# A change to a kernel

A Trainium2 kernel in raw Bass. Each change is traced through the code before it is run; then its result is given, and at the end why.

## The inputs

From the reference program:

~~~python
D_MODEL = 1024
BATCH = 1
SEQ = 512
DEPTH = 2
CHUNK = 64
Q_BLOCK = 128
N_MIXERS = 2
N_CONV_LAYERS = (DEPTH + 1) // 2
N_ATTN_LAYERS = DEPTH // 2
CONV_WIDTH = 31
N_HEADS = 8
HEAD_DIM = D_MODEL // N_HEADS // 2
V_DIM = 2 * HEAD_DIM
N_GROUPS = 4
EXPERTS_PER_GROUP = 8
N_EXPERTS = N_GROUPS * EXPERTS_PER_GROUP
TOP_K = 2
D_EXPERT = D_MODEL // 2
ROW_BLOCK = 256
EPS = 1e-6
kernel_name = "hybrid_conv_diffattn_hmoe"
_drawn_inputs = setup_inputs
def setup_inputs(seed: int = 0) -> dict:
    key = jax.random.key(seed)
    ks = iter(jax.random.split(key, 32))
    f32 = jnp.float32
    def nrm(shape, scale):
        return jax.random.normal(next(ks), shape, f32) * scale
    def gain(shape):
        return 1.0 + nrm(shape, 0.02)
    D, NC, NA = D_MODEL, N_CONV_LAYERS, N_ATTN_LAYERS
    return {
        "x": nrm((BATCH, SEQ, D), 1.0),
        "norm1_g": gain((DEPTH, D)),
        "norm2_g": gain((DEPTH, D)),
        "conv_w_in": nrm((NC, D, 2 * D), D ** -0.5),
        "conv_b_in": nrm((NC, 2 * D), 0.02),
        "conv_dw": nrm((NC, CONV_WIDTH, D), CONV_WIDTH ** -0.5),
        "conv_dw_b": nrm((NC, D), 0.02),
        "conv_ln_g": gain((NC, D)),
        "conv_ln_b": nrm((NC, D), 0.02),
        "conv_w_out": nrm((NC, D, D), D ** -0.5),
        "conv_b_out": nrm((NC, D), 0.02),
        "attn_w_qkv": nrm((NA, D, 3 * D), D ** -0.5),
        "attn_q_g": gain((NA, HEAD_DIM)),
        "attn_k_g": gain((NA, HEAD_DIM)),
        "attn_lq1": nrm((NA, HEAD_DIM), 0.1),
        "attn_lk1": nrm((NA, HEAD_DIM), 0.1),
        "attn_lq2": nrm((NA, HEAD_DIM), 0.1),
        "attn_lk2": nrm((NA, HEAD_DIM), 0.1),
        "attn_subln_g": gain((NA, V_DIM)),
        "attn_w_o": nrm((NA, D, D), D ** -0.5),
        "moe_w_grp": nrm((DEPTH, D, N_GROUPS), D ** -0.5),
        "moe_b_grp": nrm((DEPTH, N_GROUPS), 0.01),
        "moe_w_exp": nrm((DEPTH, D, N_EXPERTS), D ** -0.5),
        "moe_b_exp": nrm((DEPTH, N_EXPERTS), 0.01),
        "moe_w1": nrm((DEPTH, N_EXPERTS, D, D_EXPERT), D ** -0.5),
        "moe_w3": nrm((DEPTH, N_EXPERTS, D, D_EXPERT), D ** -0.5),
        "moe_w2": nrm((DEPTH, N_EXPERTS, D_EXPERT, D), D_EXPERT ** -0.5),
    }
def setup_inputs(seed=0):
    import zlib
    import numpy as np
    out = dict(_drawn_inputs(seed))
    spreads = {}
    factors = {'attn_q_g': 4.045,
     'attn_k_g': 3.078,
     'attn_lq1': 5.234,
     'attn_subln_g': 2.832,
     'moe_b_grp': 8.0,
     'moe_b_exp': 3.95}
    for name, (base, spread) in spreads.items():
        noise = np.random.default_rng([zlib.crc32(name.encode()), seed]).standard_normal(out[name].shape)
        drawn = base * np.exp(spread * noise) if base else spread * noise
        out[name] = __import__('jax').numpy.asarray(drawn.astype(out[name].dtype))
    for name, factor in factors.items():
        out[name] = (out[name] * factor).astype(out[name].dtype)
    return out
~~~

## The kernel

This version passes the check below. Parts that the changes do not touch are left out, as marked.

~~~python
import math
from contextlib import ExitStack
import concourse.bass as bass
from concourse import mybir
F32 = mybir.dt.float32
F16 = mybir.dt.float16
BF16 = mybir.dt.bfloat16
I32 = mybir.dt.int32
ALU = mybir.AluOpType
ACT = mybir.ActivationFunctionType
AX = mybir.AxisListType
P = 128
D = 1024
T = 512
NT = T // P
NC = D // P
EPS = 1e-6
TAPS = 31
TAP_BUFS = 3
# ... lines 20 to 22 left out
HEADS = 8
HEAD_DIM = 64
# ... lines 25 to 27 left out
EXPERTS = GROUPS * PER_GROUP
D_EXPERT = 512
ROUTES = GROUPS + EXPERTS
SLOTS = 64
ASSIGN = 2 * T
OVER = (ASSIGN - 1) // (SLOTS + 1)
TILES = EXPERTS + OVER
# ... lines 35 to 39 left out
LAYERS = 2
# ... lines 41 to 45 left out
def trunk(nc, x, norm1_g, norm2_g, conv_w_in, conv_b_in, conv_dw, conv_dw_b, conv_ln_g, conv_ln_b,
# ... lines 47 to 50 left out
    def sb(name, shape, dt=F32):
        return ctx.enter_context(nc.sbuf_tensor(name, shape, dt))
    def sem(name):
        return ctx.enter_context(nc.semaphore(name))
    with ctx:
        x_res = sb("x_res", [P, NT, D])
        hT = sb("hT", [P, NC, T])
# ... lines 58 to 60 left out
        area3 = sb("area3", [P, UNIT])
        scratch = sb("scratch", [P, 5632])
        ident = sb("ident", [P, P])
        ones = sb("ones", [P, P])
        halves = sb("halves", [P, P])
        iota_slot = sb("iota_slot", [P, P])
        iota_tile = sb("iota_tile", [P, TILES])
        iota_exp = sb("iota_exp", [P, EXPERTS])
        steps = sb("steps", [P, STEPS])
        step_count = sb("step_count", [P, 2 * NT])
        token2 = sb("token2", [P, 2, NT])
        assign2 = sb("assign2", [P, 2, NT])
        far_in = sb("far_in", [P, 1])
        far_out = sb("far_out", [P, 1])
        eps = sb("eps", [P, 1])
        mask_row = sb("mask_row", [1, P], BF16)
# ... lines 77 to 82 stand in the diff
        chan = sb("chan", [P, NC, TAPS + 5])
        qk_g = sb("qk_g", [P, 2])
        sub_g = sb("sub_g", [P, 1])
        lam_in = sb("lam_in", [P, 4, HEAD_DIM])
        small = sb("small", [P, 64])
        gates = sb("gates", [P, 2, NT])
        gain_sb = sb("gain_sb", [P, LAYERS, NC])
        ctl = sb("ctl", [1, 1 + OVER], I32)
        rows_in = sb("rows_in", [P, TILES], I32)
        rows_out = sb("rows_out", [P, TILES], I32)
        at_in = sb("at_in", [P, 2], I32)
        at_out = sb("at_out", [P, 2], I32)
        banks2 = [ctx.enter_context(nc.psum_tensor(f"banks{2 * i}_{2 * i + 1}", [P, 2, 512], F32)) for i in range(4)]
        bank = [banks2[i // 2][:, i % 2, :] for i in range(8)]
        xn_dram = [nc.dram_tensor(f"xn_dram{l}", [2 * T, D // 2], F32, kind="Internal").ap() for l in range(LAYERS)]
        y_dram = [nc.dram_tensor(f"y_dram{l}", [2 * ASSIGN, D // 2], F32, kind="Internal").ap() for l in range(LAYERS)]
        def small_at(a, n=1):
            return small[:, a:a + n]
        ssq, std, rstd = small_at(0, NT), small_at(4, NT), small_at(8, NT)
# ... lines 102 to 107 left out
        act_chain = sem("act_chain")
        pool_chain = sem("pool_chain")
        ssq_done, std_done, xn_done = sem("ssq_done"), sem("std_done"), sem("xn_done")
        rstd_done = sem("rstd_done")
        xt_ready, xt_taken = sem("xt_ready"), sem("xt_taken")
        x_done = sem("x_done")
        chan_ready, chan_taken = sem("chan_ready"), sem("chan_taken")
        glu_ready, gate_done, u_done = sem("glu_ready"), sem("gate_done"), sem("u_done")
        tap_made, tap_added, conv_done, sq_done = sem("tap_made"), sem("tap_added"), sem("conv_done"), sem("sq_done")
        diag_done, pe_taps_done, ln_rs, ln_wide = sem("diag_done"), sem("pe_taps_done"), sem("ln_rs"), sem("ln_wide")
        stats_ready, ln_var, ln_std, ln_x, ln_done = sem("stats_ready"), sem("ln_var"), sem("ln_std"), sem("ln_x"), sem("ln_done")
        bias_loaded, bias_added = sem("bias_loaded"), sem("bias_added")
        mix_ready, mix_taken = sem("mix_ready"), sem("mix_taken")
        xn_stored, logits_ready, exp_in, exp_done = sem("xn_stored"), sem("logits_ready"), sem("exp_in"), sem("exp_done")
        picks_done, ranks_ready, hot_done, lists_ready, lists_done = (
            sem("picks_done"), sem("ranks_ready"), sem("hot_done"), sem("lists_ready"), sem("lists_done"))
        lists2_ready, lists2_done, ctl_done = sem("lists2_ready"), sem("lists2_done"), sem("ctl_done")
        hot_first_done = sem("hot_first_done")
# ... lines 126 to 128 left out
        v_ready, v_done = sem("v_ready"), sem("v_done")
        s_ready, m_done, p_done, a_done = sem("s_ready"), sem("m_done"), sem("p_done"), sem("a_done")
        aT_ready, aT_done, o_ready, o_done, o_sq = sem("aT_ready"), sem("aT_done"), sem("o_ready"), sem("o_done"), sem("o_sq")
        on_std, on_done, oT_ready, oT_done = sem("on_std"), sem("on_done"), sem("oT_ready"), sem("oT_done")
        lam_sum, lam_exp = sem("lam_sum"), sem("lam_exp")
        names = ("xT_ready", "xT_taken", "up_ready", "silu_done", "h_done", "hid_ready", "hid_taken", "y_ready", "y_taken")
        main = [{n: sem(f"{n}_main{l}") for n in names} for l in range(LAYERS)]
        over = [{n: sem(f"{n}_over{l}") for n in names} for l in range(LAYERS)]
        xe_loaded = [[sem(f"xe_loaded{l}_{s}") for s in range(2)] for l in range(LAYERS)]
        y_stored = [[sem(f"y_stored{l}_{s}") for s in range(2)] for l in range(LAYERS)]
        over_xe = [sem(f"over_xe{l}") for l in range(LAYERS)]
        over_y = [sem(f"over_y{l}") for l in range(LAYERS)]
        over_w = [sem(f"over_w{l}") for l in range(LAYERS)]
        over_w2 = [sem(f"over_w2{l}") for l in range(LAYERS)]
        at_copied = [sem(f"at_copied{l}") for l in range(LAYERS)]
        at_copied_over = [sem(f"at_copied_over{l}") for l in range(LAYERS)]
# ... lines 145 to 161 left out
        xn = area1[:].rearrange("p (t f) -> p t f", t=NT)
# ... lines 163 to 169 left out
        sg = [scratch[:, base + b * T:base + (b + 1) * T] for b in range(2)]
        tap = [scratch[:, base + (2 + b) * T:base + (3 + b) * T] for b in range(TAP_BUFS)]
        pacc = [scratch[:, base + (5 + b) * T:base + (6 + b) * T] for b in range(2)]
        sums = (bank[6], bank[7])
        diag = [area3[:, w * P:(w + 1) * P] for w in range(PE_TAPS)]
        ln_mu, ln_r, ln_t = (area3[:, (PE_TAPS + k) * P:(PE_TAPS + k + 1) * P] for k in range(3))
        mu_wide, r_wide = bank[6], bank[7]
        xe = [scratch[:, s * 512:(s + 1) * 512] for s in range(2)]
        xeT = [scratch[:, 1024 + s * 512:1536 + s * 512].rearrange("p (j h k) -> p j h k", j=4, h=2) for s in range(2)]
        s_sb = [scratch[:, 2048 + s * 512:2560 + s * 512] for s in range(2)]
        h_sb = [scratch[0:SLOTS, 3072 + s * 512:3584 + s * 512] for s in range(2)]
        hidT = [scratch[:, 4096 + s * 256:4352 + s * 256].rearrange("p (j k) -> p j k", j=4) for s in range(2)]
        y_sb = [scratch[:, 4608 + s * 512:5120 + s * 512] for s in range(2)]
        extra_units = (area3[:], area2[:], hT[:].rearrange("p c t -> p (c t)"), area1[:])
        r2 = lambda a, n: scratch[:, 3264 + a:3264 + a + n]
        lg = r2(0, NT * ROUTES).rearrange("p (t r) -> p t r", t=NT)
# ... lines 186 to 192 stand in the diff
        tmp2 = scratch[:, 1024:1280]
        pick = [r2(512 + 128 * k, 128).rearrange("p (t e) -> p t e", t=NT) for k in range(2)]
        both = r2(768, 64).bitcast(F16).rearrange("p (t e) -> p t e", t=NT)
        tiles_e = r2(1056, EXPERTS)
# ... lines 197 to 207 left out
        hot_slot = scratch[:, 2048:2048 + NT * P].bitcast(F16).rearrange("p (k s) -> p k s", k=2 * NT)
        hot_tile = scratch[:, 3072:3072 + NT * TILES].bitcast(F16).rearrange("p (k s) -> p k s", k=2 * NT)
        hot_token = scratch[:, 2560:2560 + NT * TILES].bitcast(F16).rearrange("p (k s) -> p k s", k=2 * NT)
# ... lines 211 to 215 left out
        oT = area2[:].rearrange("p (h t) -> p h t", h=HEADS)
        qk_sqb = [area1[:, c * T:(c + 1) * T] for c in range(2)]
        k_rs = area1[:, 4 * T:5 * T]
        k_std = area1[:, 2 * T:3 * T]
        p_sb = [scratch[:, b * 1024:(b + 1) * 1024].rearrange("p (c k) -> p c k", c=2) for b in range(3)]
        a_sb = [scratch[:, 3072 + b * 512:3584 + b * 512] for b in range(2)]
# ... lines 222 to 227 stand in the diff
        q_ss_bank = bank[4][:, 0:2 * NT]
        k_ss_bank = bank[0]
        v_bank, aT_bank, o_bank = bank[5], bank[6], bank[7]
        mx = scratch[:, 5120:5120 + 64].rearrange("p (i c) -> p i c", c=2)
        ps = scratch[:, 5184:5184 + 64].rearrange("p (i c) -> p i c", c=2)
        r1c = scratch[:, 5248:5248 + 32]
        o_ssq = scratch[:, 5280:5280 + 32]
        o_std = scratch[:, 5312:5312 + 32]
        mx_scaled = scratch[:, 5560:5560 + 8].rearrange("p (i c) -> p i c", c=2)
        q_std = scratch[:, 5552:5552 + 2 * NT]
        o_r = scratch[:, 5344:5344 + 32]
        o_rn = scratch[:, 5376:5376 + 32]
        o_junk = scratch[:, 5408:5408 + P]
        q_rs = [scratch[:, 5536 + 2 * NT * b:5536 + 2 * NT * (b + 1)] for b in range(2)]
        ahead = (0, 4)
# ... lines 243 to 248 stand in the diff
        neg_lam = small_at(12)
        lam_t = small_at(13, 4)
        N_PRE = (0, 2)
        N_MOE = (1, 3)
        @block.sync
        def _(sp):
            def mix_unit(n, src):
                sp.dma_start(w_chunks(n), src).then_inc(unit_loaded[n % RING], 16)
            def load_unit(dst, src, done):
                sp.dma_start(dst, src).then_inc(done, 16)
            def moe_weights(l, freed, meanwhile):
# ... lines 260 to 263 left out
                def w1_of(e):
                    return w1v[e]
                def w3_of(e):
                    return w3v[e]
# ... lines 268 to 273 left out
                def to_extra(k, src, *free):
                    sp.wait_ge(*free)
                    load_unit(extra_units[k], src, extra_loaded[k])
                up, y = main[l]["up_ready"], main[l]["y_ready"]
                to_ring(0, w1_of(0), *freed[0])
# ... lines 279 to 289 stand in the diff
                to_ring(7, w1_of(4), up, 1)
                to_ring(8, w3_of(4), up, 2)
                to_ring(9, w2_of(3), up, 2)
                to_ring(10, w1_of(5), y, 1)
                to_ring(11, w3_of(5), up, 3)
                with sp.Fori(1, EXPERTS // 2 - 3) as i:
                    for s in range(2):
                        to_ring(3 * s, w2_of(i * 2 + (s + 2)), y, i * 2 + (s + 1))
                        to_ring(3 * s + 1, w1_of(i * 2 + (s + 4)), up, i * 2 + (s + 3))
                        to_ring(3 * s + 2, w3_of(i * 2 + (s + 4)), up, i * 2 + (s + 3))
                to_ring(MOE_UNITS - 8, w2_of(EXPERTS - 4), y, EXPERTS - 5)
                to_ring(MOE_UNITS - 7, w1_of(EXPERTS - 2), up, EXPERTS - 3)
                to_ring(MOE_UNITS - 6, w3_of(EXPERTS - 2), up, EXPERTS - 3)
                to_ring(MOE_UNITS - 5, w1_of(EXPERTS - 1), y, EXPERTS - 4)
                to_ring(MOE_UNITS - 4, w3_of(EXPERTS - 1), up, EXPERTS - 2)
# ... lines 305 to 324 left out
            for t in range(NT):
                sp.dma_start(x_res[:, t, :], x[0, t * P:(t + 1) * P, :]).then_inc(x_loaded[t], 16)
                if t == 0:
                    sp.dma_start(norm_g[:, 0, :], norm1_g[0].rearrange("(p c) -> p c", c=NC)).then_inc(gain_loaded, 16)
            for lo, hi in ((0, 16), (16, TAPS)):
                sp.dma_start(chan_rows[lo:hi, :], conv_dw[0, lo:hi]).then_inc(params_loaded, 16)
# ... lines 331 to 336 left out
            sp.dma_start(b_wide, conv_b_out.to_broadcast([P, D])).then_inc(bias_loaded, 16)
# ... lines 338 to 343 left out
            for s, (lo, vec) in enumerate(((0, attn_q_g), (64, attn_q_g), (0, attn_k_g), (64, attn_k_g))):
                sp.dma_start(qk_g[lo:lo + 64, s // 2:s // 2 + 1], vec[0].rearrange("(p o) -> p o", o=1)).then_inc(route_loaded, 16)
            sp.dma_start(sub_g[:], attn_subln_g[0].rearrange("(p o) -> p o", o=1)).then_inc(route_loaded, 16)
            for s, vec in enumerate((attn_lq1, attn_lk1, attn_lq2, attn_lk2)):
                sp.dma_start(lam_in[:, s, :], vec.to_broadcast([P, HEAD_DIM])).then_inc(route_loaded, 16)
            for l in range(LAYERS):
                rows = lambda w: w[l].rearrange("(p c) n -> p c n", c=NC)
                sp.dma_start(w_route[:, l, :, 0:GROUPS], rows(moe_w_grp)).then_inc(route_loaded, 16)
                sp.dma_start(w_route[:, l, :, GROUPS:ROUTES], rows(moe_w_exp)).then_inc(route_loaded, 16)
                sp.dma_start(b_route[:, l, 0:GROUPS], moe_b_grp[l:l + 1, :].to_broadcast([P, GROUPS])).then_inc(route_loaded, 16)
                sp.dma_start(b_route[:, l, GROUPS:ROUTES], moe_b_exp[l:l + 1, :].to_broadcast([P, EXPERTS])).then_inc(route_loaded, 16)
# ... lines 355 to 378 left out
            for t in range(NT):
                sp.wait_ge(x_done, 12 + t + 1)
                sp.dma_start(out[0, t * P:(t + 1) * P, :], x_res[:, t, :]).then_inc(out_stored, 16)
            sp.wait_ge(out_stored, 16 * NT)
        @block.gpsimd
        def _(pool):
            g = nc.gpsimd
            linked = [0]
            def link(ins):
                linked[0] += 1
                ins.then_inc(pool_chain, 1)
                pool.wait_ge(pool_chain, linked[0])
            g.memset(eps[:], EPS).then_inc(eps_ready, 1)
            link(g.memset(ones[:], 1.0))
            for half in range(2):
                link(g.memset(far_in[half * SLOTS:(half + 1) * SLOTS], float(FAR + half)))
                link(g.memset(far_out[half * SLOTS:(half + 1) * SLOTS], float(2 * FAR + half)))
# ... lines 396 to 404 left out
            link(g.iota(iota_slot[:].rearrange("p (a s) -> p a s", a=2), [[0, 2], [1, SLOTS]], base=0, channel_multiplier=0, allow_small_or_imprecise_dtypes=True))
            link(g.iota(iota_tile[:], [[1, TILES]], base=0, channel_multiplier=0, allow_small_or_imprecise_dtypes=True))
            link(g.iota(iota_exp[:], [[1, EXPERTS]], base=-99, channel_multiplier=0, allow_small_or_imprecise_dtypes=True))
            link(g.iota(steps[:], [[SLOTS, STEPS]], base=SLOTS, channel_multiplier=0, allow_small_or_imprecise_dtypes=True))
            link(g.iota(token2[:], [[0, 2], [2 * P, NT]], base=-FAR, channel_multiplier=2, allow_small_or_imprecise_dtypes=True))
            link(g.iota(assign2[:], [[2, 2], [4 * P, NT]], base=-2 * FAR, channel_multiplier=4, allow_small_or_imprecise_dtypes=True))
# ... lines 411 to 416 stand in the diff
            g.memset(step_count[:], 0.0).then_inc(consts_ready, 1)
            pool.wait_ge(bias_loaded, 16)
            for t in range(NT):
                pool.wait_ge(xn_done, t + 1)
                g.tensor_tensor(x_res[:, t, :], x_res[:, t, :], b_wide, ALU.add).then_inc(bias_added, 1)
            k = 0
            for ct in range(NC - 1):
                for w in range(1, POOL_TAPS):
# ... lines 425 to 428 left out
                    g.tensor_tensor(pacc[ct % 2], pacc[ct % 2], tap[(k - 1) % TAP_BUFS], ALU.add).then_inc(tap_added, 1)
            def moe_rows(l):
                m, o = main[l], over[l]
                def gather(s, e, wait_at):
                    g.tensor_copy(at_in[:, s:s + 1], rows_in[:, bass.ds(e, 1)]).then_inc(at_copied[l], 1)
# ... lines 434 to 448 left out
                def scatter(s, e, wait_at):
                    pool.wait_ge(m["y_taken"], e + 1)
                    alone(pool)
                    g.tensor_copy(at_out[:, s:s + 1], rows_out[:, bass.ds(e, 1)]).then_inc(at_copied[l], 1)
                    pool.wait_ge(at_copied[l], wait_at)
                    alone(pool)
                    g.indirect_dma_start(out=y_dram[l][:, :],
# ... lines 456 to 462 stand in the diff
                pool.wait_ge(xn_stored, 16 * NT * (l + 1))
                def next_rows(e, s, wait_at):
                    pool.wait_ge(m["xT_ready"], e - 1)
                    gather(s, e, wait_at)
# ... lines 467 to 474 left out
                def over_gather(j):
                    g.tensor_copy(at_in[:, 0:1], rows_in[:, bass.ds(j + EXPERTS, 1)]).then_inc(at_copied_over[l], 1)
# ... lines 477 to 493 left out
                with pool.If(n_over > 0):
                    pool.wait_ge(m["xT_ready"], EXPERTS - 1)
# ... lines 496 to 509 left out
        def _(act):
            a = nc.scalar
            linked = [0]
            def link(ins):
                linked[0] += 1
                ins.then_inc(act_chain, 1)
                act.wait_ge(act_chain, linked[0])
            act.wait_ge(eps_ready, 1)
            link(a.activation(small_at(21), eps[:], ACT.Sqrt))
            def norm_stats(n, t):
                if n == 0:
                    act.wait_ge(x_loaded[t], 16)
                else:
                    act.wait_ge(x_done, 4 * (n - 1) + t + 1)
                link(a.activation(junk_moe if n in N_MOE else junk, x_res[:, t, :], ACT.Square, accum_out=ssq[:, t:t + 1]))
                a.activation(std[:, t:t + 1], ssq[:, t:t + 1], ACT.Sqrt, bias=eps[:], scale=1.0 / D).then_inc(std_done, 1)
            def normalise(n, t):
                act.wait_ge(rstd_done, 4 * n + t + 1)
                a.activation(xn[:, t, :].rearrange("p (h q j) -> p h q j", h=2, j=4),
                             x_res[:, t, :].rearrange("p (q h j) -> p h q j", h=2, j=4), ACT.Copy,
                             scale=rstd[:, t:t + 1]).then_inc(xn_done, 1)
            for t in range(NT):
                norm_stats(N_PRE[0], t)
                normalise(N_PRE[0], t)
            def squares(ct):
                act.wait_ge(conv_done, ct + 1)
                a.activation(sq_ct[:, ct, :], uT[:, ct, :], ACT.Square).then_inc(sq_done, 1)
            act.wait_ge(chan_taken, 1)
            def gate(ct):
                act.wait_ge(glu_ready, ct + 1)
                a.activation(sg[ct % 2], bank[2 * (ct % 2) + 1][:], ACT.Sigmoid,
# ... lines 541 to 548 left out
            for ct in range(NC - 1):
# ... lines 550 to 552 left out
                for w in range(POOL_TAPS):
                    k = ct * (POOL_TAPS - 1) + w - 1
                    dst = pacc[ct % 2] if w == 0 else tap[k % TAP_BUFS]
                    if w >= 1 and k >= TAP_BUFS:
                        act.wait_ge(tap_added, k - TAP_BUFS + 1)
                    a.activation(dst, u_buf[ct % 2][:, w:w + T], ACT.Copy, scale=chan[:, ct, w:w + 1]).then_inc(tap_made, 1)
# ... lines 559 to 570 left out
            for ct in range(NC):
                act.wait_ge(ln_x, ct + 1)
                a.activation(uT[:, ct, :], uT[:, ct, :], ACT.Silu, bias=chan[:, ct, TAPS + 2:TAPS + 3],
                             scale=chan[:, ct, TAPS + 1:TAPS + 2]).then_inc(ln_done, 1)
            def route(l):
                n = N_MOE[l]
                for t in range(NT):
                    norm_stats(n, t)
                    normalise(n, t)
                    act.wait_ge(xn_done, 4 * n + t + 1)
                    act.dma_start(xn_dram[l][2 * t * P:2 * (t + 1) * P, :].rearrange("(p h) f -> p h f", h=2),
                                  xn[:, t, :].rearrange("p (h f) -> p h f", h=2)).then_inc(xn_stored, 16)
                act.wait_ge(exp_in, 2 * l + 1)
                a.activation(g_exp, g_dif, ACT.Exp).then_inc(exp_done, 1)
                act.wait_ge(exp_in, 2 * l + 2)
                a.activation(v4(4), v4(3), ACT.Exp).then_inc(exp_done, 1)
            def silu_of(sems, s, e1):
                act.wait_ge(sems["up_ready"], e1)
                a.activation(s_sb[s][SLOTS:P, :], bank[2 + s][0:SLOTS, :], ACT.Silu).then_inc(sems["silu_done"], 1)
            def take_y(sems, s, e1):
                act.wait_ge(sems["y_ready"], e1)
                a.activation(y_sb[s], bank[6 + s][:], ACT.Copy).then_inc(sems["y_taken"], 1)
# ... lines 593 to 632 left out
            def qk_square(h, c):
                act.wait_ge(qk_ready, 2 * h + c + 1)
                a.activation(qk_sqb[c], qk_bank[c][:], ACT.Square).then_inc(qk_sq, 1)
                if c == 0:
                    a.activation(qT[h % 2], qk_bank[0][:], ACT.Copy).then_inc(q_copied, 1)
            def take_v(h):
                act.wait_ge(v_ready, h + 1)
# ... lines 640 to 642 left out
            def probabilities(i):
# ... lines 644 to 648 left out
                for c in range(2):
                    a.activation(p_sb[i % 3][:, c, 0:W], score[:, c, 0:W], ACT.Exp, bias=mx_scaled[:, i % 4, c:c + 1],
                                 scale=q_rs[h % 2][:, 2 * b + c:2 * b + c + 1],
                                 accum_out=ps[:, i, c:c + 1]).then_inc(p_done, 1)
            def o_squares(h):
                for b in range(NT):
# ... lines 655 to 658 left out
                    a.activation(o_junk, oh[h % 2][:, b, :], ACT.Square, accum_out=o_ssq[:, i:i + 1]).then_inc(o_sq, 1)
# ... lines 660 to 695 left out
            route(1)
# ... lines 697 to 699 left out
        def _(dve):
            v = nc.vector
            linked = [0]
            def link(ins):
                linked[0] += 1
                ins.then_inc(dve_chain, 1)
                dve.wait_ge(dve_chain, linked[0])
            def invert_rms(n, t):
                dve.wait_ge(std_done, 4 * n + t + 1)
                v.reciprocal(rstd[:, t:t + 1], std[:, t:t + 1]).then_inc(rstd_done, 1)
# ... lines 710 to 716 stand in the diff
            dve.wait_ge(consts_ready, 1)
            dve.wait_ge(gain_loaded, 16)
            for t in range(NT):
                invert_rms(N_PRE[0], t)
# ... lines 721 to 725 left out
            link(v.tensor_copy(chan[:], bank[5][:, 0:NC * (TAPS + 5)].rearrange("p (c r) -> p c r", c=NC)))
            v.memset(small_at(20), 0.0).then_inc(chan_taken, 1)
            def gated(ct):
# ... lines 729 to 732 left out
                v.scalar_tensor_tensor(ub[:, PAD:PAD + T], bank[2 * (ct % 2)][:], chan[:, ct, TAPS + 3:TAPS + 4], sg[ct % 2],
                                       ALU.add, ALU.mult).then_inc(u_done, 1)
            gated(0)
            for ct in range(NC):
# ... lines 737 to 740 left out
                for k, w in enumerate(taps):
                    acc = sums[k % 2]
                    dst = uT[:, ct, :] if w == TAPS - 1 else acc
# ... lines 744 to 762 left out
                if ct < NC - 1:
                    dve.wait_ge(tap_added, (ct + 1) * (POOL_TAPS - 1))
                    link(v.tensor_tensor(last, pacc[ct % 2], last, ALU.add))
                    v.tensor_tensor(uT[:, ct, :], uT[:, ct, :], last, ALU.add).then_inc(conv_done, 1)
                else:
                    link(v.tensor_tensor(uT[:, ct, :], uT[:, ct, :], last, ALU.add))
                    dve.wait_ge(pe_taps_done, 1)
                    v.tensor_tensor(uT[:, ct, :], uT[:, ct, :], bank[0][:], ALU.add).then_inc(conv_done, 1)
# ... lines 771 to 781 left out
            def add_mix(l):
                if l == 0:
                    dve.wait_ge(bias_added, NT)
                for n in range(2):
                    for t in range(NT):
                        k = NT * n + t
                        dve.wait_ge(mix_ready, 8 * l + k + 1)
                        xs = x_res[:, t, n * 512:(n + 1) * 512]
                        ins = v.tensor_tensor(xs, xs, mix_bank(l, k)[:], ALU.add)
                        if n == 0:
                            ins.then_inc(mix_taken, 1)
                        else:
# ... lines 794 to 799 stand in the diff
            picks_kte = picks.rearrange("p (k t e) -> p k t e", k=2, t=NT)
            tmp_kte = tmp2.rearrange("p (k t e) -> p k t e", k=2, t=NT)
            slot_kt = v8(1).rearrange("p (k t) -> p k t", k=2)
            def choose(l, t):
                dve.wait_ge(logits_ready, NT * l + t + 1)
                dve.wait_ge(rstd_done, 4 * N_MOE[l] + t + 1)
                one = lambda ap: ap[:, t:t + 1]
                lg_g, lg_e = lg[:, t, 0:GROUPS], lg[:, t, GROUPS:ROUTES]
                link(v.scalar_tensor_tensor(lg[:, t, :], logit_bank[l][:, t * ROUTES:(t + 1) * ROUTES], rstd[:, t:t + 1],
                                            b_route[:, l, :], ALU.mult, ALU.add))
# ... lines 810 to 813 left out
                link(v.tensor_tensor(sel[:, t, :].rearrange("p (g e) -> p g e", g=GROUPS),
                                     lg_e.rearrange("p (g e) -> p g e", g=GROUPS), bt(g_eq[:, t, :], PER_GROUP), ALU.add))
                for k in range(2):
# ... lines 817 to 821 left out
                    link(v.tensor_scalar(pick[k][:, t, :], tmp[:, t, :], least, None, ALU.is_equal))
                    if k == 0:
                        link(v.scalar_tensor_tensor(sel[:, t, :], pick[0][:, t, :], -BIG, sel[:, t, :], ALU.mult, ALU.add))
                v.tensor_tensor(both[:, t, :], pick[0][:, t, :], pick[1][:, t, :], ALU.add).then_inc(picks_done, 1)
# ... lines 826 to 832 stand in the diff
                v.tensor_tensor(hot_first[:, first].rearrange("p t e s -> p (t e) s"),
                                iota_slot[:, 0:SLOTS].unsqueeze(1).to_broadcast([P, 2 * n, SLOTS]),
                                bt(place[:, first, :].rearrange("p t e -> p (t e)"), SLOTS), ALU.is_equal).then_inc(hot_first_done, 1)
                link(v.tensor_tensor(tmp_kte[:, :, lo:hi, :], picks_kte[:, :, lo:hi, :],
                                     ranks.unsqueeze(1).to_broadcast([P, 2, n, EXPERTS]), ALU.mult))
                link(v.tensor_reduce(slot_kt[:, :, lo:hi], tmp_kte[:, :, lo:hi, :], AX.X, ALU.add))
# ... lines 839 to 853 stand in the diff
                link(v.tensor_tensor_scan(tiles_inc, ones[:, 0:EXPERTS], tiles_e, 0.0, ALU.mult, ALU.add))
                link(v.tensor_tensor(tiles_base, tiles_inc, tiles_e, ALU.subtract))
                eight = lambda ap: ap.rearrange("p (a e) -> p a e", e=EXPERTS)
                link(v.tensor_tensor(eight(tmp2), eight(picks), tiles_base.unsqueeze(1).to_broadcast([P, 2 * NT, EXPERTS]), ALU.mult))
                link(v.tensor_reduce(v8(2), eight(tmp2), AX.X, ALU.add))
                cmp_a = cmp[:, 0:2 * NT * STEPS].rearrange("p (a s) -> p a s", s=STEPS)
                link(v.tensor_tensor(cmp_a, bt(v8(1), STEPS), steps[:].unsqueeze(1).to_broadcast([P, 2 * NT, STEPS]), ALU.is_ge))
                link(v.tensor_reduce(v8(3), cmp_a, AX.X, ALU.add))
                link(v.scalar_tensor_tensor(v8(4), v8(3), -float(SLOTS), v8(1), ALU.mult, ALU.add))
                link(v.tensor_scalar(v8(0), v8(0), 99.0, None, ALU.add))
                link(v.scalar_tensor_tensor(v8(5), v8(3), float(EXPERTS - 1), v8(2), ALU.add, ALU.add))
                link(v.tensor_tensor(v8(5), v8(5), v8(0), ALU.subtract))
                link(v.scalar_tensor_tensor(v8(5), v8(3), 0.0, v8(5), ALU.is_gt, ALU.mult))
                link(v.tensor_tensor(v8(5), v8(5), v8(0), ALU.add))
                link(v.tensor_tensor(hot_slot, iota_slot[:].unsqueeze(1).to_broadcast([P, 2 * NT, P]), bt(v8(4), P), ALU.is_equal))
                link(v.tensor_tensor(hot_tile, iota_tile[:].unsqueeze(1).to_broadcast([P, 2 * NT, TILES]), bt(v8(5), TILES), ALU.is_equal))
                v.tensor_tensor(hot_token, hot_tile, bt(token2[:].rearrange("p k t -> p (k t)"), TILES), ALU.mult).then_inc(hot_done, 1)
                take_first(l, 0)
# ... lines 872 to 878 stand in the diff
                                     iota_tile[0:1, 0:OVER].unsqueeze(2).to_broadcast([1, OVER, EXPERTS]), ALU.is_le))
                link(v.tensor_reduce(over_e[0:1, 1:OVER + 1], oc, AX.X, ALU.add))
                link(v.tensor_copy(over_e[0:1, 0:1], tiles_inc[0:1, EXPERTS - 1:EXPERTS]))
                v.tensor_scalar(ctl[:], over_e[0:1, :], float(EXPERTS), None, ALU.min).then_inc(ctl_done, 1)
                dve.wait_ge(lists2_ready, l + 1)
                v.tensor_scalar(rows_out[:], bank[6][:, 0:TILES], far_out[:], None, ALU.add).then_inc(lists2_done, 1)
                dve.wait_ge(exp_done, 2 * l + 1)
                link(v.tensor_reduce(v4(6), g_exp, AX.X, ALU.add))
                dve.wait_ge(exp_done, 2 * l + 2)
                link(v.tensor_scalar(v4(7), v4(4), 1.0, None, ALU.add))
# ... lines 889 to 891 left out
            def take_xT(l, sems, s, e1):
                n = N_MOE[l]
                dve.wait_ge(sems["xT_ready"], e1)
                v.tensor_tensor(xeT[s].rearrange("p j h k -> p (j h) k"),
                                bank[s][:].rearrange("p (c k) -> p c k", k=SLOTS),
                                gain_jh[n], ALU.mult).then_inc(sems["xT_taken"], 1)
            def hidden(sems, s, e1):
                dve.wait_ge(sems["silu_done"], e1)
                v.tensor_tensor(h_sb[s], s_sb[s][SLOTS:P, :], bank[2 + s][SLOTS:P, :], ALU.mult).then_inc(sems["h_done"], 1)
            def take_hid(sems, s, e1):
                dve.wait_ge(sems["hid_ready"], e1)
                v.tensor_copy(hidT[s].rearrange("p j k -> p (j k)"), bank[4 + s][:, 0:256]).then_inc(sems["hid_taken"], 1)
            gain_jh = {}
# ... lines 905 to 908 left out
            def experts(l):
# ... lines 910 to 928 left out
                for t in range(NT):
                    dve.wait_ge(y_loaded[t], 16 * (l + 1))
                    for k in range(2):
# ... lines 932 to 937 left out
                        else:
                            ins.then_inc(x_done, 1)
# ... lines 940 to 969 left out
            def combine(i):
# ... lines 971 to 977 left out
                v.scalar_tensor_tensor(a_sb[i % 2][:, 0:W], p_sb[i % 3][:, 1, 0:W], r1c[:, i:i + 1],
                                       p_sb[i % 3][:, 0, 0:W], ALU.mult, ALU.add).then_inc(a_done, 1)
# ... lines 980 to 990 left out
            for h, g, e in attention_steps():
# ... lines 992 to 1016 left out
                if e is not None:
                    dve.wait_ge(oT_ready, e + 1)
                    v.tensor_scalar(oT[:, e, :], aT_bank[:], sub_g[:], None, ALU.mult).then_inc(oT_done, 1)
# ... lines 1020 to 1023 left out
        def _(pe):
            mm = nc.tensor.matmul
            def transpose_xn(n, t):
                raw = n in N_MOE
                if raw:
                    pe.wait_ge(x_done, 4 * (n - 1) + t + 1)
                else:
                    pe.wait_ge(xn_done, 4 * n + t + 1)
# ... lines 1032 to 1039 left out
            def stay_warm(n, dst):
                for _ in range(n):
                    mm(dst[:], ident[:], x_res[:, 0, 0:512], start=True, stop=True)
# ... lines 1043 to 1075 left out
            for ct in range(NC):
# ... lines 1077 to 1084 left out
                last.then_inc(glu_ready, 1)
# ... lines 1086 to 1100 left out
            def mix_out(l, n0, src):
                for n in range(2):
                    loaded(pe, n0 + n)
                if l == 0:
                    for c in range(NC):
                        pe.wait_ge(ln_done, c + 1)
                        for t in range(NT):
                            last = mm(mix_bank(l, t)[:], src[:, c, t * P:(t + 1) * P], w_chunks(n0)[:, c, :],
                                      start=c == 0, stop=c == NC - 1)
                            if c == NC - 1:
                                last.then_inc(mix_ready, 1)
                for n in range(1 - l, 2):
                    for t in range(NT):
                        k = NT * n + t
                        dst = mix_bank(l, k)
                        if n == 1:
                            pe.wait_ge(mix_taken, NT * l + t + 1)
                        for c in range(NC - 1 if k < ahead[l] else 0, NC):
                            if k == 0:
                                pe.wait_ge(oT_done, c + 1)
                            last = mm(dst[:], src[:, c, t * P:(t + 1) * P], w_chunks(n0 + n)[:, c, :],
# ... lines 1122 to 1131 stand in the diff
                    pe.wait_ge(route_loaded, ROUTE_LOADS)
                dst = logit_bank[l][:, t * ROUTES:(t + 1) * ROUTES]
                if t >= 1:
# ... lines 1135 to 1174 stand in the diff
                for a in range(2 * NT):
                    last = mm(bank[6][:, 0:TILES], hot_slot[:, a, :], hot_tile[:, a, :], start=a == 0, stop=a == 2 * NT - 1)
                last.then_inc(lists2_ready, 1)
            def rows_T(sems, s):
                for j in range(4):
                    last = nc.tensor.transpose(bank[s][:, j * P:(j + 1) * P], xe[s][:, j:j + 509:4], ident[:])
                last.then_inc(sems["xT_ready"], 1)
            def up(sems, s, w1, w3, e1):
                pe.wait_ge(sems["xT_taken"], e1)
                w1c, w3c = (w.rearrange("p (c n) -> p c n", c=NC) for w in (w1, w3))
                for h in range(2):
                    for j in range(4):
                        c = 4 * h + j
                        for q, w in ((0, w1c), (1, w3c)):
                            last = mm(bank[2 + s][q * SLOTS:(q + 1) * SLOTS, :], xeT[s][:, j, h, :], w[:, c, :],
# ... lines 1190 to 1206 left out
            def experts(l):
# ... lines 1208 to 1226 left out
                def step(e, s, w1, w3, w2, first=False):
                    up_step(e, s, w1, w3)
                    if first:
                        pe.wait_ge(lists_done, l + 1)
# ... lines 1231 to 1292 left out
            def k_squares(h):
                pe.wait_ge(qk_sq, 2 * h + 2)
                pe.wait_ge(q_copied, h + 1)
                mm(k_ss_bank[:], halves[:], qk_sqb[1], start=True, stop=True).then_inc(k_ss, 1)
            def v_half(h, half):
# ... lines 1298 to 1306 left out
                if half == 1:
                    last.then_inc(v_ready, 1)
            def scores(i):
# ... lines 1310 to 1316 left out
                for c in range(2):
                    lo, hi = c * HEAD_DIM, (c + 1) * HEAD_DIM
                    mm(score[:, c, 0:W], qT[h % 2][lo:hi, b * P:(b + 1) * P], kT[h % 2][lo:hi, 0:W], start=True, stop=False,
                       skip_group_check=True)
                for c in range(2):
                    last = mm(score[:, c, W - CHUNK:W], mask_row[:], mask_col[:], start=False, stop=True,
                              skip_group_check=True)
                last.then_inc(s_ready, 1)
            def transposed(i):
# ... lines 1326 to 1329 left out
                if b == 0 and h >= 2:
                    pe.wait_ge(oT_done, h - 1)
# ... lines 1332 to 1351 left out
            def output_ahead(c):
                if c == 0:
                    loaded(pe, n0 + 6)
                    pe.wait_ge(v_done, HEADS)
                pe.wait_ge(oT_done, c + 1)
# ... lines 1357 to 1429 left out
~~~

## The check

Each version is built for the chip and then run in the instruction-level simulator with its race detector on. The run must end, and the outputs must be finite and agree with the reference within bounds. A version can fail by a data race, a semaphore race, a deadlock, NaN or inf, wrong values, a read of memory that it has not written, or a refusal by the build. The simulator fills memory that was never written with NaN and refuses most reads of bytes that still belong to an earlier tile. The race detector takes semaphore waits and drains, with what follows from them, as order. Queue order serves between TensorE's matmuls and transposes, except in the row-tile case below; on another engine it does not order a compute instruction's write after an earlier compute instruction's read, whatever the distance. It also counts as data races, when nothing orders them, two engines on one PSUM bank and 32-partition quadrant, reads included; two matmuls from different row tiles of one tiling mode into one bank and quadrant; and two Pool instructions in which different Q7 cores both read or both write the same 16 partitions, the cores being counted from each operand's start partition. A wait on an engine's compute instruction covers its earlier compute instructions. Most reads of SBUF or PSUM bytes last written under another tensor's name are refused, padding included.

## Change 1, to the kernel above

~~~diff
--- before.py
+++ after.py
@@ -77,6 +77,7 @@
         mask_col = sb("mask_col", [1, CHUNK], BF16)
         ones16 = sb("ones16", [P, P], F16)
         before16 = sb("before16", [P, P], F16)
+        zero16 = sb("zero16", [P, P], F16)
         norm_g = sb("norm_g", [P, 2 * LAYERS, NC])
         w_route = sb("w_route", [P, LAYERS, NC, ROUTES])
         b_route = sb("b_route", [P, LAYERS, ROUTES])
@@ -186,7 +187,7 @@
         miss = r2(832, 2 * NT).rearrange("p (t e) -> p t e", e=2)
         place = r2(832 + 2 * NT, 2 * NT).rearrange("p (t e) -> p t e", e=2)
         hot_first = scratch[:, 1280:1280 + NT * P].rearrange("p (t e s) -> p t e s", t=NT, e=2)
-        first_xT = banks2[0][:].rearrange("p b (c e k) -> p (b c) e k", e=2, k=SLOTS)
+        first_xT = [banks2[2 * l][:].rearrange("p b (c e k) -> p (b c) e k", e=2, k=SLOTS) for l in range(LAYERS)]
         sel = r2(256, NT * EXPERTS).rearrange("p (t e) -> p t e", t=NT)
         tmp = r2(384, NT * EXPERTS).rearrange("p (t e) -> p t e", t=NT)
         picks = r2(512, 256)
@@ -222,6 +223,7 @@
         aT = [scratch[:, 4096 + b * 512:4608 + b * 512] for b in range(2)]
         junk = scratch[:, 4608:5632]
         junk_moe = scratch[:, 1024:2048]
+        hT_moe = [scratch[:, b:b + NC * P].rearrange("p (c t) -> p c t", c=NC) for b in (0, 2048)]
         pairs = [(h, b) for h in range(HEADS) for b in range(NT)]
         score = banks2[0]
         qk_bank = [bank[2], bank[3]]
@@ -243,6 +245,9 @@
         def mix_bank(l, k):
             return bank[k % 4 + 2 * l]
         logit_bank = (bank[5], bank[1])
+        rank_bank = (bank[4], bank[0])
+        first_pair = (banks2[0], banks2[2])
+        warm_bank = bank[2]
         def attention_steps():
             for st in range(HEADS + 2):
                 yield tuple(x if 0 <= x < HEADS else None for x in (st, st - 1, st - 2))
@@ -279,11 +284,11 @@
                 to_ring(1, w3_of(0), *freed[1])
                 to_ring(2, w1_of(1), *freed[2])
                 to_ring(3, w3_of(1), *freed[3])
+                to_extra(2, w1_of(3), *((glu_ready, 8), (v_ready, HEADS))[l])
+                to_extra(0, w3_of(2), *((ln_done, NC), (oT_done, HEADS))[l])
                 to_ring(4, w2_of(0), *freed[4])
                 to_ring(5, w1_of(2), *freed[5])
-                to_extra(0, w3_of(2), mix_ready, 8 * (l + 1))
                 to_extra(1, w2_of(1), mix_ready, 8 * (l + 1))
-                to_extra(2, w1_of(3), logits_ready, NT * (l + 1))
                 sp.wait_ge(xn_stored, 16 * NT * (l + 1))
                 to_extra(3, w3_of(3), main[l]["xT_ready"], 2)
                 to_ring(6, w2_of(2), up, 1)
@@ -411,6 +416,7 @@
             link(g.memset(ident[:], 0.0))
             link(g.affine_select(out=ident[:], in_=ident[:], compare_op=ALU.not_equal, fill=1.0, base=0,
                                  pattern=[[-1, P]], channel_multiplier=1))
+            link(g.memset(zero16[:], 0.0))
             link(g.memset(ones16[:], 1.0))
             link(g.affine_select(out=before16[:], in_=ones16[:], compare_op=ALU.is_gt, fill=0.0, base=0,
                                  pattern=[[1, P]], channel_multiplier=-1))
@@ -456,7 +462,7 @@
                                          out_offset=bass.IndirectOffsetOnAxis(ap=at_out[:, s:s + 1], axis=0),
                                          in_=y_sb[s], in_offset=None,
                                          bounds_check=2 * ASSIGN - 1, oob_is_err=False).then_inc(y_stored[l][s], 16)
-                pool.wait_ge(x_done, 8 * l + 4)
+                pool.wait_ge(logits_ready, NT * l + 3)
                 for s in range(2):
                     link(g.memset(xe[s], 0.0))
                 pool.wait_ge(lists_done, l + 1)
@@ -710,7 +716,8 @@
             def take_hT(n, t):
                 for h in range(2):
                     dve.wait_ge(xt_ready, 8 * n + 2 * t + h + 1)
-                    v.tensor_tensor(hT[:, 4 * h:4 * h + 4, t * P:(t + 1) * P],
+                    dst = hT_moe[t % 2][:, 4 * h:4 * h + 4, :] if n in N_MOE else hT[:, 4 * h:4 * h + 4, t * P:(t + 1) * P]
+                    v.tensor_tensor(dst,
                                     bank[6 + h][:].rearrange("p (j t) -> p j t", j=4),
                                     norm_g[:, n, 4 * h:4 * h + 4].unsqueeze(2).to_broadcast([P, 4, P]),
                                     ALU.mult).then_inc(xt_taken, 1)
@@ -794,6 +801,8 @@
                             ins.then_inc(x_done, 1)
                             take_hT(N_MOE[l], t)
                             invert_rms(N_MOE[l], t)
+                            if t == NT - 2:
+                                slots(l, 0, NT - 2)
                             if t < NT - 1:
                                 choose(l, t)
             bt = lambda ap, k: ap.unsqueeze(2).to_broadcast([P, ap.shape[1], k])
@@ -826,7 +835,7 @@
             def slots(l, lo, hi):
                 dve.wait_ge(ranks_ready, 2 * l + (1 if hi < NT else 2))
                 n = hi - lo
-                ranks = bank[4][:, lo * EXPERTS:hi * EXPERTS].rearrange("p (t e) -> p t e", e=EXPERTS)
+                ranks = rank_bank[l][:, lo * EXPERTS:hi * EXPERTS].rearrange("p (t e) -> p t e", e=EXPERTS)
                 first = slice(lo, hi)
                 link(v.tensor_scalar(miss[:, first, :], both[:, first, 0:2], -float(FAR), float(FAR), ALU.mult, ALU.add))
                 link(v.tensor_tensor(place[:, first, :], ranks[:, :, 0:2], miss[:, first, :], ALU.add))
@@ -839,15 +848,14 @@
             def take_first(l, s):
                 m = main[l]
                 dve.wait_ge(m["xT_ready"], 2)
-                v.tensor_tensor(xeT[s].rearrange("p j h k -> p (j h) k"), first_xT[:, :, s, :], gain_jh[N_MOE[l]],
+                v.tensor_tensor(xeT[s].rearrange("p j h k -> p (j h) k"), first_xT[l][:, :, s, :], gain_jh[N_MOE[l]],
                                 ALU.mult).then_inc(m["xT_taken"], 1)
             def route(l):
-                slots(l, 0, NT - 1)
                 choose(l, NT - 1)
-                slots(l, NT - 1, NT)
+                slots(l, NT - 2, NT)
                 v.tensor_tensor(g_dif, lg[:, :, 0:GROUPS], bt(v4(0), GROUPS), ALU.subtract).then_inc(exp_in, 1)
                 v.tensor_tensor(v4(3), v4(5), v4(2), ALU.subtract).then_inc(exp_in, 1)
-                count = bank[4][:, P:P + EXPERTS]
+                count = rank_bank[l][:, P:P + EXPERTS]
                 cmp_e = cmp.rearrange("p (e s) -> p e s", s=STEPS)
                 link(v.tensor_tensor(cmp_e, bt(count, STEPS), steps[:].unsqueeze(1).to_broadcast([P, EXPERTS, STEPS]), ALU.is_gt))
                 link(v.tensor_reduce(tiles_e, cmp_e, AX.X, ALU.add))
@@ -872,7 +880,7 @@
                 dve.wait_ge(hot_done, 2 * l + 1)
                 v.tensor_tensor(hot_tile, hot_tile, bt(assign2[:].rearrange("p k t -> p (k t)"), TILES), ALU.mult).then_inc(hot_done, 1)
                 dve.wait_ge(lists_ready, l + 1)
-                v.tensor_scalar(rows_in[:], bank[4][:, 256:256 + TILES], far_in[:], None, ALU.add).then_inc(lists_done, 1)
+                v.tensor_scalar(rows_in[:], rank_bank[l][:, 256:256 + TILES], far_in[:], None, ALU.add).then_inc(lists_done, 1)
                 take_first(l, 1)
                 oc = over_cmp[0:1, :].rearrange("p (j e) -> p j e", e=EXPERTS)
                 link(v.tensor_tensor(oc, tiles_inc[0:1, :].unsqueeze(1).to_broadcast([1, OVER, EXPERTS]),
@@ -1122,10 +1130,12 @@
                                       start=c == 0, stop=c == NC - 1)
                             if n == 1 and t >= 1 and c == 1:
                                 transpose_xn(N_MOE[l], t - 1)
+                                if t == NT - 1:
+                                    ranks(l, 0, NT - 2)
                             if n == 1 and t >= 1 and c == 2:
                                 logits(l, t - 1)
                         last.then_inc(mix_ready, 1)
-                stay_warm(1, mix_bank(l, NT))
+                stay_warm(1, warm_bank)
                 transpose_xn(N_MOE[l], NT - 1)
             def logits(l, t):
                 if l == 0 and t == 0:
@@ -1135,40 +1145,44 @@
                     pe.wait_ge(picks_done, NT * l + t)
                 pe.wait_ge(xt_taken, 8 * N_MOE[l] + 2 * t + 2)
                 for c in range(NC):
-                    last = mm(dst, hT[:, c, t * P:(t + 1) * P], w_route[:, l, c, :], start=c == 0, stop=c == NC - 1)
+                    last = mm(dst, hT_moe[t % 2][:, c, :], w_route[:, l, c, :], start=c == 0, stop=c == NC - 1)
                 last.then_inc(logits_ready, 1)
-            def route(l):
-                rank = lambda t: bank[4][:, t * EXPERTS:(t + 1) * EXPERTS]
-                count = bank[4][:, P:P + EXPERTS]
-                end = NT - 1
-                pe.wait_ge(picks_done, NT * l + end)
-                for t in range(end):
+            def ranks(l, lo, hi):
+                pe.wait_ge(picks_done, NT * l + hi)
+                for t in range(lo, hi):
                     for u in range(t + 1):
-                        last = mm(rank(t), ones16[:] if u < t else before16[:], both[:, u, :], start=u == 0, stop=u == t)
+                        last = mm(rank_bank[l][:, t * EXPERTS:(t + 1) * EXPERTS], ones16[:] if u < t else before16[:], both[:, u, :],
+                                  start=u == 0, stop=u == t)
+                if hi == NT:
+                    for u in range(NT):
+                        last = mm(rank_bank[l][:, P:P + EXPERTS], ones16[:], both[:, u, :], start=u == 0, stop=u == NT - 1)
                 last.then_inc(ranks_ready, 1)
-                stay_warm(1, mix_bank(l, NT))
-                logits(l, end)
-                stay_warm(4, mix_bank(l, NT))
-                pe.wait_ge(picks_done, NT * l + NT)
-                pe.wait_ge(hot_first_done, 2 * l + 1)
-                for u in range(NT):
-                    mm(rank(end), ones16[:] if u < end else before16[:], both[:, u, :], start=u == 0, stop=u == end)
-                for u in range(NT):
-                    last = mm(count, ones16[:], both[:, u, :], start=u == 0, stop=u == end)
-                last.then_inc(ranks_ready, 1)
-                stay_warm(1, mix_bank(l, NT))
-                pe.wait_ge(xn_done, 4 * N_MOE[l] + NT)
-                pe.wait_ge(hot_first_done, 2 * l + 2)
+            def first_rows(l, lo, hi):
+                if lo == 0:
+                    for b in range(2):
+                        mm(first_pair[l][:, b, :], zero16[:], ones16[:, 0:1].to_broadcast([P, 512]), start=True, stop=False, skip_group_check=True)
+                pe.wait_ge(xn_done, 4 * N_MOE[l] + hi)
+                pe.wait_ge(hot_first_done, 2 * l + (1 if hi < NT else 2))
                 for j in range(4):
                     for h in range(2):
                         k = 2 * j + h
-                        for t in range(NT):
-                            last = mm(bank[k // 4][:, k % 4 * P:(k % 4 + 1) * P], xn[:, t, h * 512 + j:h * 512 + j + 509:4],
-                                      hot_first[:, t].rearrange("p e s -> p (e s)"), start=t == 0, stop=t == NT - 1)
-                last.then_inc(main[l]["xT_ready"], 2)
+                        for t in range(lo, hi):
+                            last = mm(first_pair[l][:, k // 4, k % 4 * P:(k % 4 + 1) * P], xn[:, t, h * 512 + j:h * 512 + j + 509:4],
+                                      hot_first[:, t].rearrange("p e s -> p (e s)"), start=False, stop=t == NT - 1,
+                                      skip_group_check=True)
+                if hi == NT:
+                    last.then_inc(main[l]["xT_ready"], 2)
+            def route(l):
+                logits(l, NT - 1)
+                pe.wait_ge(x_done, 8 * l + NT)
+                pe.wait_ge(picks_done, NT * l + NT - 1)
+                first_rows(l, 0, NT - 2)
+                ranks(l, NT - 2, NT)
+                stay_warm(1, warm_bank)
+                first_rows(l, NT - 2, NT)
                 pe.wait_ge(hot_done, 2 * l + 1)
                 for a in range(2 * NT):
-                    last = mm(bank[4][:, 256:256 + TILES], hot_slot[:, a, :], hot_token[:, a, :], start=a == 0, stop=a == 2 * NT - 1)
+                    last = mm(rank_bank[l][:, 256:256 + TILES], hot_slot[:, a, :], hot_token[:, a, :], start=a == 0, stop=a == 2 * NT - 1)
                 last.then_inc(lists_ready, 1)
             def lists2(l):
                 pe.wait_ge(hot_done, 2 * l + 2)
~~~

### Trace

1. Hunks in the diff's order.
   - `zero16` [P, P] F16 is added.
   - `first_xT` becomes a per-layer list: banks 0-1 for l=0, banks 4-5 for l=1.
   - `hT_moe` is added: scratch 0:1024 and 2048:3072.
   - `rank_bank` (4, 0), `first_pair` and `warm_bank` (bank 2) are added.
   - Sync: the loads into extra units 2 (`hT`) and 0 (`area3`) move earlier, with new waits.
   - Pool: `zero16` memset; the `xe` memset now waits for `logits_ready` NT*l+3.
   - DVE: `take_hT` writes `hT_moe` for MoE norms; in place of `slots(l, 0, NT - 1)` and `slots(l, NT - 1, NT)` in `route`, `slots(l, 0, 2)` now runs in `add_mix` at t=2 and `slots(l, 2, 4)` in `route`.
   - DVE reads of ranks, counts and lists move to `rank_bank[l]`.
   - PE: `ranks(l, 0, 2)` runs inside `mix_out`; the `first_xT` sums are split in two by `first_rows`, over a zeroing matmul.

2. Does the early `slots` wait on something that waits on it? `slots(l, 0, 2)` waits `ranks_ready` 2l+1. PE issues `ranks(l, 0, 2)` at n=1, t=3, c=1, after `transpose_xn(.., 2)`, which needs `x_done` 3 for l=0. The t=2 add gives that before DVE reaches `slots`. `ranks` waits `picks_done` 2, which `choose(l, 1)` gave in the t=1 trip. `choose(l, 2)` then needs `logits_ready` 3, issued at c=2 after `xt_taken` for t=2, also given before `slots`. The `ranks_ready` counts are 1 and 2 for layer 0, 3 and 4 for layer 1, and match `2 * l + (1 if hi < NT else 2)`. No cycle appears.

3. Is `hT_moe[0]` overwritten while PE reads it? It serves t=0 and t=2, and `logits` t=2 makes `logits_ready` NT*l+3. The pool memset of `xe` (0:1024) waits exactly that count. Between t=0 and t=2, `choose(l, 0)` in the DVE stream waits `logits_ready` 1 before `take_hT(.., 2)`. For `hT_moe[1]`, `choose(l, 1)` waits 2 before `take_hT(.., 3)`; `hot_slot` and `hot_token` (from 2048) are written after `choose(l, 3)`, which waits 4. Both halves are ordered.

4. PSUM banks. Layer 0: mix uses banks 0-3, logits 5, ranks 4, `first_pair` 0-1, warm 2. Layer 1: mix uses 2-5, logits 1, ranks 0, `first_pair` 4-5, warm 2. The zeroing matmuls come after `pe.wait_ge(x_done, 8 * l + NT)`, so the last mix reads of the pair are over. Bank 2 held k=6 at l=0 and k=4 at l=1; `transpose_xn(.., 2)` has already waited for the adds of t=0 to 2 before `stay_warm`. The zeroing matmul sets the written bits over each whole bank, so the later matmuls with `start=False` add in any interleaving of the column groups; the Trainium skill's page "PSUM — Partial Sum Buffer" states that a matmul without the first flag adds where the bit is set. Closed.

5. `zero16` is written by a linked Pool memset ahead of the `consts_ready` increment, and PE's reads come after `hot_first` matrices that DVE makes only after `dve.wait_ge(consts_ready, 1)`; the zeroing itself follows `x_done`, also from DVE. The operands are F16 SBUF, legal for TensorE.

6. Loads. At l=0, `glu_ready` 8 means the last gate and value products have read `hT`; MoE transposes no longer write it. `ln_done` NC stands after the last normalisation step that can read `ln_mu` and `ln_r` in `area3`. At l=1, uses of `area3` in attention are in lines left out, as is the order of the q, k and v products against `v_ready`; nothing printed contradicts the waits.

7. What else lives where the earlier `slots` writes? `hot_first = scratch[:, 1280:1280 + NT * P]` covers 1280:1792, with t=0 and t=1 at 1280:1536; `tmp2` is 1024:1280. And `junk_moe = scratch[:, 1024:2048]`. ACT's `norm_stats(n, t)` writes 1024 columns there for every t: `a.activation(junk_moe if n in N_MOE else junk, x_res[:, t, :], ACT.Square, ...)`. Is the last such write, t=3, before or after the early `slots`?

8. Layer 0, n=1, by hand. DVE at t=2: add (`x_done` 3), `take_hT`, `invert_rms` (waits `std_done` for t=2, so Square t=2 is over), `slots(0, 0, 2)` writing `hot_first` 1280:1536 with `hot_first_done` 1, then `choose(0, 2)`. DVE at t=3: add, `x_done` 4. ACT's `norm_stats(1, 3)` does `act.wait_ge(x_done, 4 * (n - 1) + t + 1)`, that is 4. So Square t=3 always starts after the early `slots` has finished, and it writes 1024:2048 over the one-hot matrices of token blocks 0 and 1. Nothing rewrites them: `slots(0, 2, 4)` has `first = slice(2, 4)`, columns 1536:1792. In the old code `slots(l, 0, NT - 1)` stood in `route(l)`, after `invert_rms(.., 3)` had waited for the `std_done` that follows Square t=3, so that conflict did not exist.

9. Is PE's read of these columns ordered against that Square? `first_rows(0, 0, 2)` reads `hot_first[:, 0]` and `hot_first[:, 1]` after these waits: `xt_taken` of t=3 (inside `logits`), `x_done` 4, `picks_done` 3, `xn_done` 4+2, `hot_first_done` 1. `xn_done` 6 covers ACT only up to `normalise(1, 1)`. `picks_done` 3 comes from `choose(0, 2)`, before the t=3 trip. `xt_taken` for t=3 comes from `take_hT(1, 3)`, which precedes `invert_rms(1, 3)`, the first DVE wait on Square t=3's successor. `x_done` 4 is what starts that Square. None of them covers it. So the ACT write to 1280:1536 and the PE read of it have no order. The first wait that would cover it, `xn_done` 4+4, is in `first_rows(0, 2, 4)`, after the reads.

10. Lines 1032 to 1039 of `transpose_xn` are left out; a wait there concerns banks 6 and 7, and the printed ones are on `x_done` and `xn_done`. Even if an order existed by that route, it would put the Square ahead of the read, and the rows of the first slots would be gathered with squares of activations in place of ones and zeros.

11. Weighing. The overwrite of `hot_first` blocks 0 and 1 is certain on every schedule and in both layers, and would give wrong rows. The unordered pair, ACT Square against the PE matmul read, is met earlier than any output comparison, because the race detector works from semaphore order. Everything else examined closed. The forecast is a data race on scratch 1280:1536, with wrong values behind it.

Verdict before the run: it fails with a data race (chance of passing: 4 in 100).

### Result

The version failed with a data race.

~~~text
RaceCondition: Single-core race (core 0)
READ(scratch) without proper synchronization with prior op WRITE(scratch) which is Activation instruction #156, but this READ is only synchronized with Activation instructions through #153.
Prior Instruction I-1457 : ACT Activation wait:S[x_done]>=4 out=[dt.float32@scratch_set+1024:[[5632, 128], [1, 1024]], dt.float32@small_set+3:[[64, 128], [1, 1]]] in=[dt.float32@x_res_set+3072:[[4096, 128], [1, 1024]], 0, 1, 0] func=ActivationFunctionType.Square  update:S[act_chain]++1
Current Instruction I-4319 :  PE Matmult wait:S[hot_first_done]>=1 out=[dt.float32@banks0_1_set:[[1024, 128], [1, 128]]] in=[dt.float32@scratch_set+1280:[[5632, 128], [1, 128]], dt.float32@area1_set:[[4096, 128], [4, 128]]] start_tensor_calc=False stop_tensor_calc=False tile_size=(128, 128) tile_position=(0, 0) 
~~~

## Trying a fix

Steps 7 to 9 found this. The message's WRITE, I-1457, is Square of block 3 (`x_done` 4, `scratch` 1024:2048). Its READ, PE's I-4319, takes `hot_first` at 1280 after `hot_first_done` 1. A repair needs a throwaway target away from `hot_first`; `xn[:, t, :]` suits, since `normalise` overwrites it next.

~~~diff
--- before.py
+++ after.py
@@ -223,5 +223,4 @@
         aT = [scratch[:, 4096 + b * 512:4608 + b * 512] for b in range(2)]
         junk = scratch[:, 4608:5632]
-        junk_moe = scratch[:, 1024:2048]
         hT_moe = [scratch[:, b:b + NC * P].rearrange("p (c t) -> p c t", c=NC) for b in (0, 2048)]
         pairs = [(h, b) for h in range(HEADS) for b in range(NT)]
@@ -528,5 +527,5 @@
                 else:
                     act.wait_ge(x_done, 4 * (n - 1) + t + 1)
-                link(a.activation(junk_moe if n in N_MOE else junk, x_res[:, t, :], ACT.Square, accum_out=ssq[:, t:t + 1]))
+                link(a.activation(xn[:, t, :] if n in N_MOE else junk, x_res[:, t, :], ACT.Square, accum_out=ssq[:, t:t + 1]))
                 a.activation(std[:, t:t + 1], ssq[:, t:t + 1], ACT.Sqrt, bias=eps[:], scale=1.0 / D).then_inc(std_done, 1)
             def normalise(n, t):
~~~

The squares no longer touch `scratch` 1024:2048, so the early matrices survive in both layers. Each square block lands in the `area1` block that `normalise(n, t)` fills after `rstd_done`, so only finished values reach the DMA and PE. The new risk is an older use of `area1` that `x_done` does not cover; the mix sources still in use are likely elsewhere. The moved weight loads and the split PSUM sums have not yet been confirmed by a run. Chance of passing: 80 in 100.

The patched version passed the check.

The run confirms that with the squares in `xn[:, t, :]` no race is reported and the outputs agree; the patched version was not run on a chip. It cures the fault, adds no wait, and keeps the early `slots`, the split sums and the earlier loads. It gives up no part of the change. That the mix sources lie outside `area1` was a guess at left-out lines; the pass bears on it in the simulator only. The changed line serves both layers.

## Why change 1 failed

The checker takes semaphore waits, with what follows from them, as order; a count made before a write started cannot cover that write. Before the change, `slots` ran in `route`, after `invert_rms` for t=3 had waited for the `std_done` that follows the last Square.

A chip could go wrong too. The Trainium skill's architecture page says engines run in parallel and synchronize only through semaphores, so PE could read squares in place of one-hots (not run).

The trace in hindsight. Right cause: steps 7 to 9 decided it.

Step 9 is false in "The first wait that would cover it, `xn_done` 4+4, is in `first_rows(0, 2, 4)`". `ranks(l, NT - 2, NT)` runs earlier and waits for `picks_done` 4; that comes from `choose(0, 3)`, after `invert_rms` for t=3. It still follows the bad reads.

Step 11 is false in "would give wrong rows" on every schedule: the overwrite is certain, but an unordered read may come first.

Step 6 rests on left-out lines for the loads. The patched version keeps the banks, counts and loads of steps 2 to 6 and passed, settling those doubts for the simulator only. No separate second fault was named.

To carry over. When a producer is moved earlier, list every write to its buffer, throwaway outputs included, that used to finish before it, and check that waits still order each one before the producer or after the last reader of what it makes.
